# A change to a kernel

A Trainium2 kernel in raw Bass. Each change is traced through the code before it is run; then its result is given, and at the end why.

## The inputs

From the reference program:

~~~python
D_MODEL = 1024
BATCH = 1
SEQ = 512
DEPTH = 2
HEAD_DIM = 64
ROPE_THETA = 10000.0
BLOCK = 128
NORM_EPS = 1e-6
NEG_INF = -1e30
DA_HEADS = D_MODEL // (2 * HEAD_DIM)
DA_QK = DA_HEADS * 2 * HEAD_DIM
DA_V = DA_HEADS * 2 * HEAD_DIM
WINDOW = 128
SW_HEADS = D_MODEL // HEAD_DIM
SW_KV_HEADS = 4
SW_GROUP = SW_HEADS // SW_KV_HEADS
FFN_HIDDEN = ((8 * D_MODEL // 3 + 255) // 256) * 256
N_A = DEPTH // 2
N_B = DEPTH - N_A
GRID_W = 64
CTX_LEN = 256
A_WIDTH = 512
B_WIDTH = 512
A_CONV = 3
B_CONV = 31
AB_IN = 3 * A_WIDTH + 2 * B_WIDTH
AB_OUT = A_WIDTH + B_WIDTH
N_HEADS = 16
N_KV_HEADS = 4
Q_GROUP = N_HEADS // N_KV_HEADS
Q_W = N_HEADS * HEAD_DIM
KV_W = N_KV_HEADS * HEAD_DIM
D_FF = 2816
FFN_CONV = 3
EPS = 1e-6
NEG_INF_2 = -1e30
N_EVEN = (DEPTH + 1) // 2
N_ODD = DEPTH // 2
_drawn_inputs = setup_inputs
def setup_inputs(seed=0):
    out = dict(first_inputs(seed))
    for name, value in second_inputs(seed + 1).items():
        if name != "x":
            out[name + "_2"] = value
    return out
def setup_inputs(seed=0):
    import zlib
    import numpy as np
    out = dict(_drawn_inputs(seed))
    spreads = {}
    factors = {'ffn_norm': 3.273,
     'da_q_norm': 3.487,
     'da_k_norm': 3.353,
     'da_lambda': 3.36,
     'da_subln': 3.102,
     'kv_norm': 8.0,
     'k_norm': 8.0,
     'sw_q_norm': 8.0,
     'sw_sinks': 30.795,
     'ctx_2': 12.54,
     'norm_mix_2': 8.0,
     'norm_ffn_2': 64.0,
     'conv_b_bias_2': 200.0,
     'ln_b_gain_2': 200.0,
     'ln_b_bias_2': 200.0,
     'sinks_2': 8.0,
     'final_norm_2': 24.229,
     'c_ctx_2': 3.214,
     'conv_b_2': 6.582,
     'w_qkv_2': 2.681,
     'w_o_2': 2.706}
    for name, (base, spread) in spreads.items():
        noise = np.random.default_rng([zlib.crc32(name.encode()), seed]).standard_normal(out[name].shape)
        drawn = base * np.exp(spread * noise) if base else spread * noise
        out[name] = __import__('jax').numpy.asarray(drawn.astype(out[name].dtype))
    for name, factor in factors.items():
        out[name] = (out[name] * factor).astype(out[name].dtype)
    return out
~~~

## The kernel

This version passes the check below. Parts that the changes do not touch are left out, as marked.

~~~python
import math
import numpy as np
import concourse.bass as bass
from concourse import mybir
from contextlib import ExitStack
F32 = mybir.dt.float32
F32R = mybir.dt.float32r
BF16 = mybir.dt.bfloat16
I32 = mybir.dt.int32
ALU = mybir.AluOpType
ACT = mybir.ActivationFunctionType
AX = mybir.AxisListType.X
P = 128
D = 1024
KT_D = D // P
# ... lines 16 to 18 left out
HD = 64
EPS = 1e-6
# ... lines 21 to 23 left out
LAMBDA_INIT = 0.8 - 0.6 * math.exp(-0.3 * 0)
# ... lines 25 to 40 left out
def make_plan():
    stages = []
    n = dict(block=0, lin=0, tile=0, gate=0, conv=0, norm=0, hset=0, rms=0, ht=0)
    loads = [0, 0, 0, 0]
    def add(kind, blocks, **kw):
        st = dict(kind=kind, nb=blocks, loads0=list(loads), **{key + "0": v for key, v in n.items()}, **kw)
# ... lines 47 to 52 stand in the diff
        else:
            for s in range(4):
                loads[s] += blocks // 4
            n["lin"] += blocks
        n["tile"] += {"ffn": blocks // 2, "cffn": blocks // 2, "mix_b": blocks}.get(kind, 0)
        n["gate"] += {"ffn": blocks // 2, "cffn": blocks // 2, "mix_a": blocks // 2, "mix_c": blocks // 2}.get(kind, 0)
        n["conv"] += blocks if kind == "cffn" else 0
# ... lines 60 to 73 left out
    def ffn(up_kind, layer, toks, tag, next_toks, gates=None, feed=None):
        t0 = tile = 0
        last_tile, loads = [None] * 4, [0] * 4
        def mod_of(groups, per):
# ... lines 78 to 80 left out
            m = dict(layer=layer, n0=tile, per=per, count=min(per * groups, 48 - tile), before=list(last_tile),
                     loads0=list(loads))
# ... lines 83 to 88 left out
        for part, tiles in enumerate(F_PARTS):
# ... lines 90 to 124 left out
    for st, after in zip(stages, stages[1:]):
# ... lines 126 to 128 left out
    for st, after in zip(ring, ring[1:] + [None]):
        st["after"] = after
    for st, before in zip(ring, [None] + ring[:-1]):
# ... lines 132 to 141 left out
def program(nc, dram, out):
    stages = make_plan()
    stack = ExitStack()
    with stack:
        def sbuf(name, shape, dt=F32, where=stack):
            return where.enter_context(nc.sbuf_tensor(name, shape, dt))
        def sem(name):
            return stack.enter_context(nc.semaphore(name))
        X = sbuf("X", [P, KT_D, ALL])
        w_raw = sbuf("w_raw", [P, 4 * D])
# ... lines 152 to 165 left out
        tok_ms = sbuf("tok_ms", [P, 24])
        tok_r = sbuf("tok_r", [P, 24])
        half = sbuf("half", [P, 24])
        work = sbuf("work", [P, 4 * 832])
        wk = work[:].rearrange("p (a n) -> p a n", a=4)
        trig = sbuf("trig", [P, 2, 4, 32])
        lam_e = sbuf("lam_e", [P, 4])
        neg_lam = sbuf("neg_lam", [P, 1])
# ... lines 174 to 180 stand in the diff
        swa_tab = sbuf("swa_tab", [P, 512])
        neg_sink = sbuf("neg_sink", [P, 2, 16])
        sink_e = sbuf("sink_e", [P, 4])
        sw_sum = sbuf("sw_sum", [P, 4])
        def layout(*items):
            at = ExitStack()
            got = [sbuf(name, shape, dt, at) for name, shape, dt in items]
# ... lines 188 to 201 left out
        _, da_qk, da_v, da_T, o_hi, o_lo, da_osb, da_tab_c, da_tab_s, da_osq, da_aT = layout(
# ... lines 203 to 213 left out
            ("sw_sq", [P, 4, ALL], F32))
        _, second_raw = layout(("second_gap", [P, 16 * D], F32), ("second_raw", [P, 3 * D], F32))
        ang, turns = work[:, 512:640], work[:, 640:768]
# ... lines 217 to 222 stand in the diff
        pb = psum[:].rearrange("p (b n) -> p b n", b=8)
        def ps_lin(s, a=0, b=ALL):
            return psum[:, s * 1024 + a:s * 1024 + b]
        def ps_of(st, s, a=0, b=ALL):
# ... lines 227 to 230 left out
        s_loaded = [sem(f"raw_loaded{s}") for s in range(4)]
        s_hi = sem("w_hi_ready")
        s_lo = sem("w_lo_ready")
# ... lines 234 to 263 left out
        s_modd = sem("mod_summed")
        s_trig = sem("trig_args_ready")
        s_trigd = sem("trig_done")
# ... lines 267 to 274 stand in the diff
                    "krms", "krope", "klo", "rms", "rope", "qlo", "mx", "sinkx", "inv", "vzero", "invw", "osb", "olo", "kpr", "pr", "whi")
# ... lines 276 to 281 stand in the diff
                         if st.get("mod") and st["mod"]["layer"] == 0 and u < st["mod"]["per"]) for u in range(4)]
        MOD_TILES = 48
        def padded(q):
# ... lines 285 to 287 left out
        def vcol(name, i=0):
            o = VEC[name][0]
            return vec[:, o + i:o + i + 1]
# ... lines 291 to 350 left out
        def loads_of(st, b, grp=None):
# ... lines 352 to 356 left out
        def _(sp):
            sp.dma_start(pos_i[:], dram["pos"]).then_inc(s_small, 16)
            sp.dma_start(row[:], dram["row"]).then_inc(s_small, 16)
            sp.dma_start(vec[:, 0:KT_D], dram["vec"][:, 0:KT_D]).then_inc(s_gain, 16)
            for k in range(KT_D):
                sp.dma_start(X[:, k, 0:SEQ], dram["x"][:, k, :]).then_inc(s_xk[k], 16)
                sp.dma_start(w_raw[:, 384 * k:384 * (k + 1)], dram["da_qkv"][0, :, 384 * k:384 * (k + 1)])\
                    .then_inc(s_first[k] if k < 2 else s_xk[k], 16)
            sp.dma_start(vec[:, KT_D:], dram["vec"][:, KT_D:]).then_inc(s_in, 16)
            sp.dma_start(ident[:], dram["ident"]).then_inc(s_in, 16)
            sp.dma_start(masks[:], dram["masks"]).then_inc(s_in, 16)
            sp.dma_start(axial[:], dram["axial"]).then_inc(s_in, 16)
            for c in (slice(0, 3 * D // 2), slice(3 * D // 2, 3 * D)):
                sp.dma_start(second_raw[:, c], dram["da_qkv"][1, :, c]).then_inc(s_loaded[0], 16)
            def load_mod(m, g, slot):
                before = m["before"][slot] if isinstance(g, int) and g == 0 else m["n0"] + m["per"] * (g - 1) + slot
                if before is not None:
                    sp.wait_ge(s_modd, before + (MOD_TILES * m["layer"] + 1))
                sp.dma_start(mod_w[slot], dram["w_mod"][m["per"] * g + (MOD_TILES * m["layer"] + m["n0"] + slot), :, :])\
                  .then_inc(s_modl[slot], 16)
            def load(st, b, bi, wait, ncol_src=None):
                n, raw, _, idx = slot_of(st, b)
                if not (isinstance(wait, int) and wait <= 0):
                    sp.wait_ge(s_lo, wait)
                sp.dma_start(w_raw[:, raw:raw + n], dram[st["w"]][bi, :, :]).then_inc(s_loaded[idx], 16)
            for st in stages:
                if "nb" not in st:
                    continue
# ... lines 385 to 392 stand in the diff
                        same = prev["kind"] in ("kv", "q")
                        load(st, b, b, b0 + b - 1 if same or b >= 2 else b0)
                else:
                    linear = prev is not None and prev["kind"] not in ("heads", "kv", "q")
                    m = st.get("mod")
                    for b in range(4):
                        load(st, b, b, b0 + b - 3 if linear else b0)
                        if m and m["n0"] and b < m["per"]:
                            load_mod(m, 0, b)
                    if m and m["n0"] == 0:
                        sp.wait_ge(s_mm, b0)
                        if m["layer"]:
                            sp.wait_ge(s_modd, MOD_TILES)
                        sp.dma_start(mod_c[:], dram["c"]).then_inc(s_cl, 16)
# ... lines 407 to 419 left out
            for kt in range(KT_D):
                sp.wait_ge(s_ht, 8 * stages[-1]["ht0"] + kt + 1)
                sp.dma_start(out[:, kt, :], X[:, kt, 0:SEQ]).then_inc(s_out, 16)
            sp.wait_ge(s_out, 16 * KT_D)
        @block.gpsimd
        def _(pool):
            pool.wait_ge(s_const, 1)
# ... lines 427 to 433 stand in the diff
                pool.tensor_tensor(ang.rearrange("p (t f) -> p t f", t=4), posf.unsqueeze(2).broadcast_to([P, 4, 32]),
                                   rows("inv_freq").unsqueeze(1).broadcast_to([P, 4, 32]), ALU.mult)
                pool.drain()
                ROUND = 1.5 * 2.0 ** 23
                for period in (2 * math.pi * 4096, 2 * math.pi):
# ... lines 439 to 454 left out
                pool.tensor_scalar(ang, mag, -1.0, math.pi / 2, ALU.mult, ALU.add).then_inc(s_trig, 1)
                pool.drain()
            g_head = g4.rearrange("p (n h f) -> p n h f", n=4, h=2)
# ... lines 458 to 465 stand in the diff
                pool.wait_ge(s_trigd, 1)
            def head_table(t):
                cos = trig[:, 0, t, :].unsqueeze(1).broadcast_to([P, 4, 32])
                sin = trig[:, 1, t, :].unsqueeze(1).broadcast_to([P, 4, 32])
# ... lines 470 to 498 left out
            for st in stages:
                if st["kind"] == "norm":
                    root(0, st["toks"] // P, s_ms, st["rms0"] + 1, s_pw)
                elif st["kind"] == "layernorm":
                    root(0, 6, s_ln["ms"], 1, s_ln["pw"])
                elif st["kind"] == "heads":
                    for n in range(7):
                        if n < 2:
                            head_table(n + 2)
                        root(8 + 4 * (n % 2), 12 + 4 * (n % 2), s_da["rms"], n + 1, s_da["pr"])
                    with pool.Fori(0, 6) as h:
                        for t in range(4):
# ... lines 511 to 520 stand in the diff
                    pool.wait_ge(s_modd, MOD_TILES)
                    rope_tables()
                    pool.wait_ge(s_mm, st["block0"])
                    pool.memset(sw_va, 0.0).then_inc(s_swt["a"]["vzero"], 1)
                elif st["kind"] == "kv" and st["tag"] == "a":
                    for t in range(4):
                        root(8 + 4 * (t % 2), 12 + 4 * (t % 2), s_swt["a"]["krms"], t + 1, s_swt["a"]["kpr"])
                elif st["kind"] == "kv":
                    pool.wait_ge(s_mm, st["block0"])
                    pool.memset(sw_va, 0.0)
                    pool.memset(sw_vb[:], 0.0).then_inc(s_swt["b"]["vzero"], 1)
                elif st["kind"] == "q":
                    S = s_swt[st["tag"]]
                    def widen(m):
# ... lines 535 to 541 stand in the diff
                        if m < 14 and not st["ctx"]:
                            root(q_root(m + 2), q_root(m + 2) + 4, S["rms"], m + 3, S["pr"])
        @block.scalar
        def _(act):
            act.wait_ge(s_const, 1)
            act.activation(ratio[:, 2:3], ones[:, 0:1], ACT.Copy)
# ... lines 548 to 554 left out
            for k in range(KT_D):
                act.wait_ge(s_xk[k], 16 if k < 2 else 32)
                act.activation(hx_hi[:, k, :], X[:, k, 0:SEQ], ACT.Copy, scale=vcol("attn_norm0", k)).then_inc(s_hhi, 1)
                if k < 2:
                    act.wait_ge(s_first[k], 16)
                cols = slice(384 * k, 384 * (k + 1))
                act.activation(w_hi[:, cols], w_raw[:, cols], ACT.Copy).then_inc(s_whi0 if k < KT_D - 1 else s_hi, 1)
                if k >= 3:
                    act.wait_ge(s_acc, k - 1 if k > 3 else 2)
                act.activation(wk[:, SQ_SLOT[k % 3], 0:SEQ], X[:, k, 0:SEQ], ACT.Square).then_inc(s_sq, 1)
# ... lines 565 to 567 left out
            act.wait_ge(s_loaded[0], 32)
            for part in range(3):
                act.activation(w_hi[:, 3 * D + D * part:4 * D + D * part], second_raw[:, D * part:D * part + D], ACT.Copy)\
                   .then_inc(s_whi0 if part < 2 else s_hi, 1)
# ... lines 572 to 578 left out
            def split(st, b, bi, grp=None):
                n, raw, off, idx = slot_of(st, b)
                act.wait_ge(s_loaded[idx], 16 * loads_of(st, b, grp))
# ... lines 582 to 596 left out
            def linear(st, evac):
                nb = st["nb"]
# ... lines 599 to 629 left out
            def evac_resid(st):
                if st["squares"] == ALL:
                    act.wait_ge(s_ctx, 16)
                def f(b, s, i):
# ... lines 634 to 637 left out
                    if st["feed"]:
                        gain = vcol(st["feed"], b) if st["feed"] != "none" else 1.0
                        act.activation(hx_hi[:, b, :], X[:, b, 0:n], ACT.Copy, scale=gain).then_inc(s_hhi, 1)
                    act.activation(wk[:, s % 2, 0:n], X[:, b, 0:n], ACT.Square).then_inc(s_sq, 1)
# ... lines 642 to 657 left out
            def evac_cffn(st):
                toks = st["toks"]
                base = VEC[f"conv_ffn{st['layer']}"][0]
                def f(b, s, i):
# ... lines 662 to 665 left out
                    act.activation(wk[:, s, 0:toks], ps_of(st, s, 0, toks), ACT.Copy,
                                   scale=vec[:, bass.ds(b + col, 1)]).then_inc(s_ctap, 1)
# ... lines 668 to 698 left out
            def layernorm(st):
                for j in range(4):
# ... lines 701 to 703 left out
                    act.activation(wk[:, j % 2, 0:ALL], conv_out[:, j, :], ACT.Square).then_inc(s_ln["sq"], 1)
                    act.drain()
                for j in range(4):
                    act.wait_ge(s_ln["t"], j + 1)
                    act.activation(wk[:, 2 + j % 2, 0:ALL], wk[:, j % 2, 0:ALL], ACT.Silu,
                                   bias=vcol("ln_bias", j)).then_inc(s_ln["s"], 1)
# ... lines 710 to 725 left out
            def heads(st):
                S = s_da
                def evac_proj(n, t, par, first=False):
                    bank = t if first else t % 2
                    root = tok_r[:, t:t + 1]
                    act.wait_ge(S["pj"], n + 1)
                    if first and t == 0:
                        act.wait_ge(s_pw, 1)
# ... lines 734 to 741 stand in the diff
                def turned(n, t, par):
                    act.wait_ge(S["trq"], n + 1)
                    act.activation(da_T[:, par, :].rearrange("p (c n) -> p c n", c=2)[:, :, t * P:(t + 1) * P],
# ... lines 745 to 750 left out
                                   pb[:, 4 + i % 2, 0:(i + 1) * P], ACT.Copy).then_inc(S["ate"], 1)
                def outputs_high(h):
                    act.wait_ge(S["otr"], h + 1)
# ... lines 754 to 764 stand in the diff
                       .then_inc(s_hi if part == 2 else S["whi"], 1)
                def slot(h, par, i, first=False, more=True, new=True):
                    j = 4 * h + i
                    for c in range(2):
                        u = 2 * i + c
                        act.wait_ge(S["mx"], 8 * h + (u + 1))
                        act.activation(work[:, 1024 * (i % 2) + 512 * c:1024 * (i % 2) + 512 * c + (i + 1) * P],
                                       pb[:, 2 + c, 0:(i + 1) * P], ACT.Exp, bias=neg_max[:, u:u + 1],
                                       accum_out=row_sum[:, u:u + 1]).then_inc(S["ex"], 1)
                    if not (first and i == 0):
# ... lines 775 to 784 stand in the diff
                        turned(j + 3, 3, par)
                    elif more:
                        turned(j + 3, i - 1, 1 - par)
                evac_proj(0, 0, 0, first=True)
                evac_proj(1, 1, 0, first=True)
                constants()
                evac_proj(2, 2, 0, first=True)
# ... lines 792 to 817 left out
            def kv(st):
                S = s_swt[st["tag"]]
                nt = 6 if st["ctx"] else 4
                def root(t):
                    return tok_r[:, t:t + 1] if st.get("late") else 1.0
# ... lines 823 to 825 left out
                for n in range(2 * nt):
# ... lines 827 to 832 left out
                    if n < nt:
                        if n >= 2:
                            act.wait_ge(S["krope"], n - 1)
                        act.activation(kv_buf(st, 512 + 256 * (n % 2), 768 + 256 * (n % 2)), pb[:, t, 0:256], ACT.Copy,
                                       scale=root(t))
# ... lines 838 to 840 left out
                    else:
                        at = HD * (2 * t + 1)
                        act.activation(sw_va[:, :, at:at + HD], pb[:, t, 0:P].rearrange("p (g f) -> p g f", g=2), ACT.Copy,
                                       scale=root(t))
                        r = act.activation(sw_vb[:, :, at:at + HD],
                                           pb[:, t, P:2 * P].rearrange("p (g f) -> p g f", g=2), ACT.Copy,
                                           scale=root(t))
# ... lines 848 to 851 left out
            def swa(st):
                S = s_swt[st["tag"]]
                def evac_proj(m):
# ... lines 855 to 857 left out
                    root = 1.0 if st["ctx"] else tok_r[:, m % 4:m % 4 + 1]
# ... lines 859 to 867 left out
                def exps(p, x):
                    hh = HALF_HEADS[p % 2][x]
                    col = 4 * (p // 2 % 4) + hh
                    act.wait_ge(S["mx"], 2 * p + x + 1 if st["ctx"] else p + 1)
                    w0, w1 = span(st, p, x)
                    e = e_slot(st, p, x)
                    root = 1.0 if st["ctx"] else tok_r[:, q_root(p // 2) + hh:q_root(p // 2) + hh + 1]
                    r = act.activation(work[:, e:e + (w1 - w0)], psum[:, w0:w1], ACT.Exp, bias=neg_max[:, col:col + 1],
                                       scale=root, accum_out=row_sum[:, col:col + 1])
# ... lines 877 to 892 left out
                def spread_out(m):
                    act.wait_ge(S["spr"], m + 1)
                    if m:
                        act.wait_ge(S["osb"], m)
                    act.activation(sw_invb[:], pb[:, 5, 256:512], ACT.Copy).then_inc(S["invb"], 1)
                    act.drain()
                def outs(m):
                    g, t = m // 4, m % 4
                    act.wait_ge(S["osb"], m + 1)
# ... lines 902 to 904 left out
                def refill(b, part):
                    n, raw, off, idx = slot_of(st, b)
                    if part == 0:
                        act.wait_ge(s_loaded[idx], 16 * loads_of(st, b))
                        act.wait_ge(s_mm, st["block0"] + b - 1)
                    if st.get("wgain"):
                        for k in range(4 * part, 4 * part + 4):
                            r = act.activation(w_hi[:, off + 256 * k:off + 256 * (k + 1)],
                                               w_raw[:, raw + 256 * k:raw + 256 * (k + 1)], ACT.Copy, scale=vcol(st["wgain"], k))
                    else:
                        r = act.activation(w_hi[:, off + D * part:off + D * (part + 1)],
                                           w_raw[:, raw + D * part:raw + D * (part + 1)], ACT.Copy)
                    r.then_inc(s_hi if part else S["whi"], 1)
                    act.drain()
# ... lines 919 to 924 left out
                for p in range(34):
                    m, half = p // 2, p % 2
# ... lines 927 to 968 left out
        def _(dve):
            def bc(ap, n):
                return ap.unsqueeze(2).broadcast_to([P, ap.shape[1], n])
# ... lines 972 to 977 left out
            dve.memset(ratio[:, 0:1], 0.0).then_inc(s_ev, 4)
            dve.drain()
            dve.memset(ratio[:, 1:2], 0.0).then_inc(s_a, 2)
            dve.drain()
            def means(st):
                nt = st["toks"] // P
                dve.wait_ge(s_ss, st["rms0"] + 1)
                dve.tensor_scalar(tok_ms[:, 0:nt], ps_lin(2, 0, nt), 1.0 / D, EPS, ALU.mult, ALU.add).then_inc(s_ms, 1)
# ... lines 986 to 1000 left out
            dve.tensor_reduce(lam_e[:, 0:2], lam_p.rearrange("p (a n) -> p a n", a=2), AX, ALU.add).then_inc(s_trig, 1)
            dve.drain()
            dve.wait_ge(s_gain, 16)
            for k in range(KT_D):
# ... lines 1005 to 1011 left out
                cols = slice(384 * k, 384 * (k + 1))
# ... lines 1013 to 1019 left out
            for part in range(3):
# ... lines 1021 to 1024 left out
                cols = slice(3 * D + D * part, 4 * D + D * part)
# ... lines 1026 to 1054 left out
            def low_weights(st, off, raw, k):
                cols = slice(off + 256 * k, off + 256 * (k + 1))
                return dve.scalar_tensor_tensor(w_lo[:, cols], w_raw[:, raw + 256 * k:raw + 256 * (k + 1)],
                                                vcol(st["wgain"], k), w_hi[:, cols].bitcast(F32), ALU.mult, ALU.subtract)
            def linear(st, evac):
                nb = st["nb"]
# ... lines 1061 to 1063 left out
                def mod(s, i):
# ... lines 1065 to 1067 left out
                    for c in range(2):
                        r = dve.scalar_tensor_tensor(mod_out[c], mod_w[s].rearrange("p (a n) -> p a n", a=4), 1.0,
                                                     mod_c[:, c, :].rearrange("p (a n) -> p a n", a=4), ALU.mult, ALU.mult,
                                                     accum_out=mods[:, m["layer"], c, bass.ds(m["per"] * i + (m["n0"] + s), 1)])
# ... lines 1072 to 1145 left out
            def low_part(q, src, toks, value, tile=None, hi=a_hi, lo=a_lo):
                dve.wait_ge(s_ahi, value)
# ... lines 1148 to 1305 left out
            def mean_squares(sq, col, n, width, done):
                dve.tensor_reduce(tok_ms[:, col:col + n], sq, AX, ALU.add)
                dve.drain()
                dve.tensor_scalar(tok_ms[:, col:col + n], tok_ms[:, col:col + n], 1.0 / width, EPS, ALU.mult, ALU.add)\
                   .then_inc(done, 1)
                dve.drain()
            def rotate(x, t1, t2, tc, ts, done=None):
# ... lines 1313 to 1318 left out
                if done is not None:
                    r.then_inc(done, 1)
                dve.drain()
            def heads(st):
                S = s_da
                def rope(n, t):
# ... lines 1325 to 1332 stand in the diff
                    dve.wait_ge(S["pr"], n + 1)
                    dve.tensor_tensor(x.rearrange("p (n f) -> p n f", n=4), t1.rearrange("p (n f) -> p n f", n=4),
                                      bc(tok_r[:, 8 + 4 * (t % 2):12 + 4 * (t % 2)], HD), ALU.mult).then_inc(S["rope"], 1)
                    dve.drain()
                def combine(h, par, i):
# ... lines 1338 to 1347 stand in the diff
                    dve.drain()
# ... lines 1349 to 1359 stand in the diff
                    dve.drain()
                def outputs_low(h):
                    dve.wait_ge(S["ohi"], h + 1)
                    dve.scalar_tensor_tensor(o_lo[:, h, :], pb[:, 6, :], sub_gain[:, 0:1], o_hi[:, h, :].bitcast(F32),
                                             ALU.mult, ALU.subtract).then_inc(S["olo"], 1)
                    dve.drain()
                def refill(h, par, part):
                    cols = slice(3 * D * par + D * part, 3 * D * par + D * (part + 1))
                    if part < 2:
                        dve.wait_ge(S["whi"], 2 * h + (part + 1))
                    else:
# ... lines 1371 to 1378 stand in the diff
                    for c in range(2):
                        u = 2 * i + c
                        dve.wait_ge(S["sc"], 8 * h + (u + 1))
                        dve.tensor_reduce(neg_max[:, u:u + 1], pb[:, 2 + c, 0:(i + 1) * P], AX, ALU.max,
                                          negate=True).then_inc(S["mx"], 1)
# ... lines 1384 to 1402 stand in the diff
                dve.wait_ge(s_tabs, 4)
                dve.wait_ge(s_in, 16 * LOADS_IN)
# ... lines 1405 to 1411 stand in the diff
                with dve.Fori(0, 2) as p:
                    for par in (1, 0):
                        for i in range(4):
                            slot(2 * p + (2 - par), par, i)
                for i in range(4):
                    slot(5, 1, i)
                for i in range(4):
                    slot(6, 0, i, new=False)
                    if i in (1, 2):
                        split(st["after"], i - 1, i - 1)
# ... lines 1422 to 1428 stand in the diff
                S = s_swt[st["tag"]]
                nt = 6 if st["ctx"] else 4
                k_tab = kv_tmp[:, 2560:3072]
# ... lines 1432 to 1434 left out
                def k_low(t):
                    dve.wait_ge(S["khi"], t + 1)
                    cols = slice(t * P, (t + 1) * P)
                    dve.tensor_tensor(sw_k[HD:P, :, cols], pb[HD:P, 6 + t % 2, :].rearrange("p (g n) -> p g n", g=4),
                                      sw_k[HD:P, :, cols].bitcast(F32), ALU.subtract).then_inc(S["klo"], 1)
# ... lines 1440 to 1477 left out
            def swa(st):
# ... lines 1479 to 1493 left out
                def doubled(m):
                    if m:
                        dve.wait_ge(S["trq"], m)
                    dve.tensor_tensor(sw_dup[:], twice(t1), twice(t2), ALU.add).then_inc(S["rope"], 1)
# ... lines 1498 to 1503 left out
                def maxima(p):
# ... lines 1505 to 1507 left out
                    if st["ctx"]:
                        for x in range(2):
# ... lines 1510 to 1514 left out
                            dve.tensor_tensor(neg_max[:, c:c + 1], neg_max[:, c:c + 1],
                                              sinks[:, sk + hs[x]:sk + hs[x] + 1], ALU.min).then_inc(S["mx"], 1)
                        dve.drain()
                    else:
# ... lines 1519 to 1524 left out
                        dve.wait_ge(S["pr"], m + 1)
# ... lines 1526 to 1528 left out
                        dve.tensor_tensor(neg_max[:, two], neg_max[:, two], sinks[:, sk + hs[0]:sk + hs[0] + 3:2],
                                          ALU.min).then_inc(S["mx"], 1)
# ... lines 1531 to 1538 left out
                def inverses(m):
                    if m:
                        dve.wait_ge(S["invw"], m)
                    dve.wait_ge(S["ex"], 4 * m + 4 if st["ctx"] else 2 * m + 2)
# ... lines 1543 to 1549 stand in the diff
                    dve.tensor_tensor(sw_osb[:], pb[:, 5, 0:256], sw_invb[:], ALU.mult).then_inc(S["osb"], 1)
                    dve.drain()
                def low_outs(m):
                    g, t = m // 4, m % 4
                    dve.wait_ge(S["ohi"], m + 1)
                    dst = (slice(None), slice(2 * g, 2 * g + 2), slice(t * P, (t + 1) * P))
                    dve.tensor_tensor(o_lo[dst], sw_osb[:].rearrange("p (a n) -> p a n", a=2),
                                      o_hi[dst].bitcast(F32), ALU.subtract).then_inc(S["olo"], 1)
                    dve.drain()
                def refill(b, part):
                    n, raw, off, idx = slot_of(st, b)
                    if part == 0:
                        dve.wait_ge(S["whi"], b - 1)
                    else:
                        dve.wait_ge(s_hi, st["block0"] + b + 1)
                    cols = slice(off + D * part, off + D * (part + 1))
                    if st.get("wgain"):
                        for k in range(4 * part, 4 * part + 4):
                            r = low_weights(st, off, raw, k)
                    else:
                        r = dve.tensor_tensor(w_lo[:, cols], w_raw[:, raw + D * part:raw + D * (part + 1)],
                                              w_hi[:, cols].bitcast(F32), ALU.subtract)
                    if part:
                        r.then_inc(s_lo, 1)
                    dve.drain()
# ... lines 1575 to 1579 left out
                for p in range(35):
                    m, half = p // 2, p % 2
# ... lines 1582 to 1620 left out
        def _(pe):
# ... lines 1622 to 1626 left out
            def spread(st_toks, done):
# ... lines 1628 to 1630 left out
                r.then_inc(done, 1)
# ... lines 1632 to 1664 left out
            def start(st, b):
                pe.wait_ge(s_lo, b + (st["block0"] + 1))
                pe.wait_ge(s_ev, b + (st["lin0"] + 1))
            def operand(st, k):
# ... lines 1669 to 1672 left out
                elif st["before"]["kind"] == "heads":
                    pe.wait_ge(s_da["olo"], k + 1)
                elif k == 0:
                    pe.wait_ge(s_swt[st["before"]["tag"]]["olo"], 16)
# ... lines 1677 to 1709 left out
            def heads(st):
                S = s_da
                def project(n, t, par, h):
                    if t == 0:
                        pe.wait_ge(s_lo, h + (st["block0"] + 1))
# ... lines 1715 to 1724 left out
                def turn_qk(n, t):
                    pe.wait_ge(S["rope"], n + 1)
# ... lines 1727 to 1746 left out
                def turn(j, i):
                    pe.wait_ge(S["comb"], j + 1)
# ... lines 1749 to 1761 left out
                def turn_outputs(h):
                    pe.wait_ge(S["osc"], h + 1)
# ... lines 1764 to 1879 left out
            def swa(st):
# ... lines 1881 to 1988 left out
                for p in range(33):
                    m, half = p // 2, p % 2
# ... lines 1991 to 2028 left out
def kernel(**inputs):
# ... lines 2030 to 2034 left out
    def blocks(w, tiles, k0=0, k=KT_D):
# ... lines 2036 to 2040 left out
    dram = {}
# ... lines 2042 to 2057 left out
    inv = 1.0 / (np.float32(10000.0) ** (np.arange(0, HD, 2, dtype=np.float32) / np.float32(HD)))
# ... lines 2059 to 2070 left out
    scale = np.float32(HD ** -0.5)
# ... lines 2072 to 2100 left out
    for name, value in dram.items():
# ... lines 2102 to 2107 left out
~~~

## The check

Each version is built for the chip and then run in the instruction-level simulator with its race detector on. The run must end, and the outputs must be finite and agree with the reference within bounds. A version can fail by a data race, a semaphore race, a deadlock, NaN or inf, wrong values, a read of memory that it has not written, or a refusal by the build. The simulator fills memory that was never written with NaN and refuses most reads of bytes that still belong to an earlier tile. The race detector takes semaphore waits and drains, with what follows from them, as order. Queue order serves between TensorE's matmuls and transposes, except in the row-tile case below; on another engine it does not order a compute instruction's write after an earlier compute instruction's read, whatever the distance. It also counts as data races, when nothing orders them, two engines on one PSUM bank and 32-partition quadrant, reads included; two matmuls from different row tiles of one tiling mode into one bank and quadrant; and two Pool instructions in which different Q7 cores both read or both write the same 16 partitions, the cores being counted from each operand's start partition. A wait on an engine's compute instruction covers its earlier compute instructions. Most reads of SBUF or PSUM bytes last written under another tensor's name are refused, padding included.

## Change 1, to the kernel above

~~~diff
--- before.py
+++ after.py
@@ -47,6 +47,8 @@
         n["block"] += blocks
         if kind == "heads":
             loads[0] += blocks
+            loads[1] += blocks - 2
+            loads[2] += blocks - 2
         elif kind in ("kv", "q"):
             loads[0] += blocks // 2
             loads[2] += blocks // 2
@@ -174,7 +176,8 @@
         sub_gain = sbuf("sub_gain", [P, 1])
         row_sum = sbuf("row_sum", [P, 16])
         neg_max = sbuf("neg_max", [P, 16])
-        inv0 = sbuf("inv0", [P, 8])
+        inv0 = sbuf("inv0", [P, 2, 4, 2])
+        out_eps = sbuf("out_eps", [P, 4])
         ratio = sbuf("ratio", [P, 4])
         sw_vb = sbuf("sw_vb", [P, 2, 13 * HD])
         inv_wide = sbuf("inv_wide", [P, 4, HD])
@@ -217,6 +220,7 @@
         mag, trig_t, posf = work[:, 1344:1472], work[:, 1472:1600], work[:, 1600:1604]
         lam_p = work[:, 2176:2304]
         g4, g4_neg = work[:, 3072:3328], mag
+        head_sq = sw_vb[:, :, 0:4 * (HD + 1)].rearrange("p a (n f) -> p a n f", n=4)
         _, sw_va = layout(("va_gap", [P, 12 * D], F32), ("sw_va", [P, 2, 4 * D], F32))
         sw_va = sw_va[:, :, 3 * D:3 * D + 13 * HD]
         psum = stack.enter_context(nc.psum_tensor("psum", [P, 8 * 512], F32))
@@ -267,8 +271,8 @@
         s_ln = {k: sem(f"ln_{k}") for k in ("conv", "mu", "cent", "sq", "ss", "ms", "pw", "rb", "t", "s")}
         names = ("pj", "trq", "sc", "tra", "av", "otr",
                  "pje", "qte", "ex", "ate", "osq", "ohi",
-                 "rms", "rope", "mx", "comb", "osb", "oms", "osc", "olo",
-                 "pr", "por", "whi")
+                 "rms", "rope", "mx", "comb", "osb", "osc", "olo",
+                 "pr", "por", "whi", "wlo")
         s_da = {k: sem(f"da_{k}") for k in names}
         sw_names = ("kpj", "ktr", "pj", "trq", "sc", "tre", "av", "spr",
                     "kpe", "khi", "pje", "rot", "qhi", "ex", "ete", "invb", "ohi", "sinke",
@@ -276,6 +280,7 @@
         only_a = ("krms", "kpr", "rms", "pr")
         s_swt = {t: {k: sem(f"sw{t}_{k}") for k in sw_names if t == "a" or k not in only_a}
                  for t in ("a", "b")}
+        FIRST_REFILL, REFILL = ((), (0,), (1,), (2,)), ((0, 1), (), (), (2,))
         LOADS_IN = 4
         SQ_SLOT = (0, 1, 3)
         LOADS_MOD = [sum(-(-(st["mod"]["count"] - u) // st["mod"]["per"]) for st in stages
@@ -385,8 +390,18 @@
                 b0, nb = st["block0"], st["nb"]
                 prev = st["before"]
                 if st["kind"] == "heads":
-                    with sp.Fori(2, nb) as i:
-                        load(st, 0, i, i + b0)
+                    def load_part(bi, part):
+                        cols = slice(D * part, D * (part + 1))
+                        sp.dma_start(w_raw[:, cols], dram[st["w"]][bi, :, cols]).then_inc(s_loaded[part], 16)
+                    sp.wait_ge(s_lo, b0 + 1)
+                    for part in range(3):
+                        load_part(2, part)
+                    with sp.Fori(3, nb) as i:
+                        for part in range(2):
+                            sp.wait_ge(s_da["wlo"], 2 * i + (part - 5))
+                            load_part(i, part)
+                        sp.wait_ge(s_lo, i + b0)
+                        load_part(i, 2)
                     sp.dma_start(X[:, :, SEQ:ALL], dram["ctx"]).then_inc(s_ctx, 16)
                 elif st["kind"] in ("kv", "q"):
                     for b in range(nb):
@@ -427,7 +442,14 @@
             def root(a, b, ready, value, done):
                 pool.wait_ge(ready, value)
                 pool.tensor_tensor(tok_r[:, a:b], tok_ms[:, a:b], half[:, a:b], ALU.pow).then_inc(done, 1)
+            def root_of_sum(a, b, ready, value, done):
+                pool.wait_ge(ready, value)
+                pool.tensor_tensor(tok_ms[:, a:b], tok_ms[:, a:b], out_eps[:], ALU.add)
+                pool.drain()
+                pool.tensor_tensor(tok_r[:, a:b], tok_ms[:, a:b], half[:, a:b], ALU.pow).then_inc(done, 1)
             def angles():
+                pool.memset(head_sq[:, :, :, HD:HD + 1], HD * EPS)
+                pool.memset(out_eps[:], P * EPS)
                 pool.wait_ge(s_small, 32)
                 pool.tensor_copy(posf, pos_i[:])
                 pool.drain()
@@ -458,8 +480,8 @@
             g_head_neg = g4_neg.rearrange("p (n f) -> p n f", n=4)
             def head_gains():
                 gains_qk = rows("da_qk_norm")
-                pool.tensor_scalar(g4[:, 0:128], gains_qk[:, 0:128], HD ** -0.5, None, ALU.mult)
-                pool.tensor_copy(g4[:, 128:256], gains_qk[:, 128:256])
+                pool.tensor_scalar(g4[:, 0:128], gains_qk[:, 0:128], 1.0, None, ALU.mult)
+                pool.tensor_scalar(g4[:, 128:256], gains_qk[:, 128:256], HD ** 0.5, None, ALU.mult)
                 pool.drain()
                 pool.tensor_scalar(g_head_neg, g_head[:, :, 1, :], -1.0, None, ALU.mult)
                 pool.drain()
@@ -511,10 +533,10 @@
                             n = t + 7
                             root(8 + 4 * (n % 2), 12 + 4 * (n % 2), s_da["rms"], 4 * h + (n + 1), s_da["pr"])
                             if t == 1:
-                                root(16, 20, s_da["oms"], h + 1, s_da["por"])
+                                root_of_sum(16, 20, s_da["osq"], h + 1, s_da["por"])
                     root(12, 16, s_da["rms"], 32, s_da["pr"])
-                    root(16, 20, s_da["oms"], 7, s_da["por"])
-                    root(16, 20, s_da["oms"], 8, s_da["por"])
+                    root_of_sum(16, 20, s_da["osq"], 7, s_da["por"])
+                    root_of_sum(16, 20, s_da["osq"], 8, s_da["por"])
                     rope_gains()
                     pool.memset(sw_vb[:], 0.0)
                 elif st.get("w") == "fup0_2":
@@ -535,7 +557,7 @@
                         if m:
                             pool.wait_ge(S["spr"], m)
                         pool.wait_ge(S["inv"], m + 1)
-                        pool.tensor_copy(inv_wide[:], inv0[:, 0:4].unsqueeze(2).broadcast_to([P, 4, HD])).then_inc(S["invw"], 1)
+                        pool.tensor_copy(inv_wide[:], inv0[:, 0, 0:2, :].rearrange("p a c -> p (a c)").unsqueeze(2).broadcast_to([P, 4, HD])).then_inc(S["invw"], 1)
                     for m in range(-2, 17):
                         if m >= 1:
                             widen(m - 1)
@@ -734,8 +756,8 @@
                     act.activation(da_qk[:, t, :], pb[:, bank, 0:256], ACT.Copy, scale=root)
                     if not (isinstance(n, int) and n < 2):
                         act.wait_ge(S["rms"], n - 1)
-                    act.activation(work[:, 2048 + 256 * (t % 2):2304 + 256 * (t % 2)], pb[:, bank, 0:256], ACT.Square,
-                                   scale=root)
+                    act.activation(head_sq[:, t % 2, :, 0:HD], pb[:, bank, 0:256].rearrange("p (n f) -> p n f", n=4),
+                                   ACT.Square, scale=root)
                     if t == 0 and not (isinstance(n, int) and n < 8):
                         act.wait_ge(S["av"], n - 4)
                     act.activation(da_v[:, par, t, :], pb[:, bank, 256:384], ACT.Copy, scale=root).then_inc(S["pje"], 1)
@@ -754,11 +776,13 @@
                     act.activation(o_hi[:, h, :], pb[:, 6, :], ACT.Copy, scale=sub_gain[:, 0:1]).then_inc(S["ohi"], 1)
                 def output_squares(h):
                     act.wait_ge(S["osb"], h + 1)
-                    act.activation(da_osq[:], da_osb[:].rearrange("p t e -> p (t e)"), ACT.Square)\
-                       .then_inc(S["osq"], 1)
+                    for t in range(4):
+                        r = act.activation(da_osq[:, t * P:(t + 1) * P], da_osb[:, t, :], ACT.Square,
+                                           accum_out=tok_ms[:, 16 + t:17 + t])
+                    r.then_inc(S["osq"], 1)
                 def refill(h, par, part):
+                    act.wait_ge(s_loaded[part], 16 * (h + (st["loads0"][part] + (1 if part else 3))))
                     if part == 0:
-                        act.wait_ge(s_loaded[0], 16 * (h + (st["loads0"][0] + 3)))
                         act.wait_ge(s_mm, h + (st["block0"] + 1))
                     cols = slice(3 * D * par + D * part, 3 * D * par + D * (part + 1))
                     act.activation(w_hi[:, cols], w_raw[:, D * part:D * (part + 1)], ACT.Copy)\
@@ -775,10 +799,11 @@
                         weights(j - 1, (i - 1) % 4)
                     if i == 1 and not first:
                         output_squares(h - 1)
-                    if i and new:
-                        refill(h, par, i - 1)
                     if i == 3 and not first:
                         outputs_high(h - 1)
+                    if new:
+                        for part in (FIRST_REFILL if first else REFILL)[i]:
+                            refill(h, par, part)
                     if more:
                         evac_proj(j + 4, i, 1 - par)
                     if i == 0:
@@ -1325,8 +1350,8 @@
                     t1, t2 = work[:, 2560:2816], work[:, 2816:3072]
                     x = da_qk[:, t, :]
                     dve.wait_ge(S["pje"], n + 1)
-                    mean_squares(work[:, 2048 + 256 * (t % 2):2304 + 256 * (t % 2)].rearrange("p (n f) -> p n f", n=4),
-                                 8 + 4 * (t % 2), 4, HD, S["rms"])
+                    dve.tensor_reduce(tok_ms[:, 8 + 4 * (t % 2):12 + 4 * (t % 2)],
+                                      head_sq[:, t % 2], AX, ALU.add).then_inc(S["rms"], 1)
                     rotate(x, t1, t2, da_tab_c[:, t], da_tab_s[:, t])
                     dve.tensor_tensor(t1, t1, t2, ALU.add)
                     dve.drain()
@@ -1338,10 +1363,9 @@
                     e0 = work[:, 1024 * (i % 2):1024 * (i % 2) + (i + 1) * P]
                     e1 = work[:, 1024 * (i % 2) + 512:1024 * (i % 2) + 512 + (i + 1) * P]
                     dve.wait_ge(S["ex"], 8 * h + (2 * i + 2))
-                    dve.reciprocal(ratio[:, i:i + 1], row_sum[:, 2 * i + 1:2 * i + 2])
-                    dve.reciprocal(inv0[:, 4 * par + i:4 * par + i + 1], row_sum[:, 2 * i:2 * i + 1])
-                    dve.drain()
-                    dve.scalar_tensor_tensor(ratio[:, i:i + 1], ratio[:, i:i + 1], row_sum[:, 2 * i:2 * i + 1],
+                    dve.reciprocal(inv0[:, par, i, :], row_sum[:, 2 * i:2 * i + 2])
+                    dve.drain()
+                    dve.scalar_tensor_tensor(ratio[:, i:i + 1], inv0[:, par, i, 1:2], row_sum[:, 2 * i:2 * i + 1],
                                              neg_lam[:], ALU.mult, ALU.mult)
                     dve.drain()
                     dve.scalar_tensor_tensor(e0, e1, ratio[:, i:i + 1], e0, ALU.mult, ALU.add).then_inc(S["comb"], 1)
@@ -1349,11 +1373,8 @@
                 def outputs(h, par):
                     dve.wait_ge(S["av"], 4 * h + 4)
                     dve.tensor_tensor(da_osb[:], pb[:, 7, :].rearrange("p (t e) -> p t e", t=4),
-                                      bc(inv0[:, 4 * par:4 * par + 4], P), ALU.mult).then_inc(S["osb"], 1)
-                    dve.drain()
-                def output_means(h):
-                    dve.wait_ge(S["osq"], h + 1)
-                    mean_squares(da_osq[:].rearrange("p (t e) -> p t e", t=4), 16, 4, P, S["oms"])
+                                      bc(inv0[:, par, :, 0], P), ALU.mult).then_inc(S["osb"], 1)
+                    dve.drain()
                 def output_norm(h):
                     dve.wait_ge(S["por"], h + 1)
                     dve.tensor_tensor(da_osb[:], da_osb[:], bc(tok_r[:, 16:20], P), ALU.mult).then_inc(S["osc"], 1)
@@ -1371,8 +1392,7 @@
                         dve.wait_ge(s_hi, h + (st["block0"] + 3))
                     r = dve.tensor_tensor(w_lo[:, cols], w_raw[:, D * part:D * (part + 1)], w_hi[:, cols].bitcast(F32),
                                           ALU.subtract)
-                    if part == 2:
-                        r.then_inc(s_lo, 1)
+                    r.then_inc(s_lo if part == 2 else S["wlo"], 1)
                     dve.drain()
                 def slot(h, par, i, first=False, more=True, new=True):
                     j = 4 * h + i
@@ -1384,19 +1404,18 @@
                     dve.drain()
                     if i == 1 and not first:
                         outputs(h - 1, 1 - par)
-                    if i == 2 and not first:
-                        output_norm(h - 1)
                     if i == 0:
                         rope(j + 3, 3)
                     elif more:
                         rope(j + 3, i - 1)
-                    combine(h, par, i)
-                    if i == 1 and not first:
-                        output_means(h - 1)
-                    if i and new:
-                        refill(h, par, i - 1)
+                    if i == 2 and not first:
+                        output_norm(h - 1)
                     if i == 3 and not first:
                         outputs_low(h - 1)
+                    combine(h, par, i)
+                    if new:
+                        for part in (FIRST_REFILL if first else REFILL)[i]:
+                            refill(h, par, part)
                 for t in range(3):
                     dve.wait_ge(s_tabs, t + 1)
                     rope(t, t)
@@ -1405,7 +1424,7 @@
                 dve.wait_ge(s_trigd, 2)
                 dve.tensor_scalar(neg_lam[:], lam_e[:, 3:4], lam_e[:, 2:3], LAMBDA_INIT, ALU.subtract, ALU.subtract)
                 dve.drain()
-                dve.tensor_scalar(sub_gain[:], vcol("subln"), 1.0 - LAMBDA_INIT, None, ALU.mult)
+                dve.tensor_scalar(sub_gain[:], vcol("subln"), (1.0 - LAMBDA_INIT) * math.sqrt(P), None, ALU.mult)
                 dve.drain()
                 for i in range(4):
                     slot(0, 0, i, first=True)
@@ -1422,7 +1441,6 @@
                 for i in range(4):
                     slot(7, 1, i, more=False, new=False)
                 outputs(7, 1)
-                output_means(7)
                 output_norm(7)
                 outputs_low(7)
             def kv(st):
@@ -1543,7 +1561,7 @@
                     dve.wait_ge(S["sinke"], m + 1)
                     dve.tensor_tensor(sw_sum[:], row_sum[:, 4 * (m % 4):4 * (m % 4) + 4], sink_e[:], ALU.add)
                     dve.drain()
-                    dve.reciprocal(inv0[:, 0:4], sw_sum[:]).then_inc(S["inv"], 1)
+                    dve.reciprocal(inv0[:, 0, 0:2, :].rearrange("p a c -> p (a c)"), sw_sum[:]).then_inc(S["inv"], 1)
                     dve.drain()
                 def outputs(m):
                     dve.wait_ge(S["invb"], m + 1)
~~~

### Trace

1. Hunks in order.
 - `make_plan`: heads now add 6 to `loads[1]` and `loads[2]`.
 - `inv0` becomes [P,2,4,2], and `out_eps` is new.
 - `head_sq` is a view of `sw_vb`, 4×65 columns per half.
 - `oms` goes, `wlo` comes, and the `REFILL` tables are added.
 - SP loads the heads' weights in three parts on `s_loaded[0..2]`, and block 2 is gated by `s_lo` at `b0 + 1`.
 - Pool: `root_of_sum`, the eps memsets, changed q/k gains, and a new view in `widen`.
 - ACT: squares into `head_sq`, output squares with `accum_out`, per-part load waits, reordered slot.
 - DVE: rope sums, one reciprocal of two columns, no `output_means`, `wlo` increments, reordered slot, `sub_gain` scaled by sqrt(P), `inv0` views.

2. Load counts. Heads have 8 blocks. `s_loaded[0]` gets two increments of 16 from `second_raw` and six from parts 0, so 8. `s_loaded[1]` and `s_loaded[2]` get six each, matching `blocks - 2`. The ACT refill waits at h=0 for 48, 16, 16; at h=3 for 96, 64, 64; at h=5 for 128, 96, 96. The totals agree with the plan.

3. Overwriting of `w_raw`. Block 0 fills columns 0 to 3071 in eight pieces of 384. Block 1 lies in `second_raw`. PE's `pe.wait_ge(s_lo, h + (st["block0"] + 1))` shows that `s_lo` 1 means block 0 is split. Is a wait for 1 enough for the bytes? DVE's low split subtracts `w_hi`, so it follows ACT's high copy; both readers of `w_raw` are done. The bytes are covered, as far as the left-out lines 1013 to 1019 follow that protocol.

4. What else did the old gate of 2 order? The old loop ran `load(st, 0, i, i + b0)` from i=2, waiting for `s_lo` ≥ 2. Value 2 needs block 1's low split, which needs ACT's high copy of `second_raw`, which sits after `act.wait_ge(s_loaded[0], 32)`. So the third increment of `s_loaded[0]` could not be issued before that wait had passed.

5. Now the new gate: `sp.wait_ge(s_lo, b0 + 1)` and then `load_part(2, 0)` with `.then_inc(s_loaded[0], 16)`. ACT's order is the k loop to k=7 (`s_hi` 1), lines 565 to 567 left out, then the wait for 32. `s_lo` 1 depends on `s_hi` 1, on `s_gain` and on block 0's loads, all before ACT's wait. Could it depend on the `second_raw` DMAs some other way? The printed SP lines only issue those two DMAs; no SP wait follows them before this gate. The printed DVE lines turn to block 1 only in their later `for part in range(3)`. No printed line gives the missing order.

6. Semaphore values. Let the first `second_raw` half have landed: 16. Block 0 is split, `s_lo` is 1, and SP issues block 2 part 0. Its increments can arrive while part of the second half is outstanding, and the count can reach 32. ACT's wait passes, and ACT reads columns 1536 to 3071 of `second_raw`, which may be unwritten. Does sharing the SP queue order them? The Trainium skill's page "DMA: Bandwidth & Descriptors" states that completion is not FIFO per issuing engine, and that two DMAs in flight sharing one semaphore can satisfy a wait early, as engines' partial increments mix. The queue does not close it. The increment at `load_part(2, 0)` and the wait for 32 are unordered.

7. Remaining SP loads. At i=3 the part 0 wait is `wlo` 1, part 1 is 2, part 2 is `s_lo` 3; at i=5 they are 5, 6, 5; at i=7 they are 9, 10, 7. Each follows the DVE read of that part in refill h=i-3, which followed ACT's wait on the previous load. These reuse their semaphores safely. Parts 1 and 2 of block 2 start from zero on their own semaphores.

8. Refill order. h=0 does parts 0, 1, 2 at i=1, 2, 3; later heads do 0 and 1 at i=0 and 2 at i=3. At h=1 ACT waits for `s_mm` 2; block 1's last projection feeds `evac_proj(7)` in slot 0, i=3, so it comes earlier. `whi` and `wlo` each count two per head, in the same order on both engines.

9. `head_sq`. Pool writes the eps columns at the start of `angles`; DVE reduces 65 columns per group, the sum of squares plus 64·EPS. The first rope waits for `s_tabs`, whose left-out Pool work uses the angles. Dropping 1/64 multiplies the root by 1/8: q's gain goes from 1/8 to 1 and k's from 1 to 8, both matching. The later `pool.memset(sw_vb[:], 0.0)` follows the `rms` 32 wait.

10. Output norm. `accum_out` gives each token's sum into `tok_ms` 16 to 19, Pool adds 128·EPS behind `osq`, drains and takes the root; `sub_gain` carries sqrt(128). The next head's accumulation follows `osb`, and DVE produced that after `por`, so the reuse is ordered. `inv0[:, par, i, :]` supplies both reciprocals, with a drain before the ratio.

11. Slot moves. `outputs_low(h-1)` now precedes `combine(h, par, 3)`. Could ACT's `otr` wait need that combine through PE? The PE slot order is left out, so this stays open. It is not needed for the finding.

12. Forecast: the arithmetic and refill counts hold. The earliest fault is the lowered gate in step 6, present in the dependency graph on every schedule: block 2's increment can meet ACT's wait for 32. The possible stale or unwritten read of `second_raw` is its consequence, and a slot deadlock is only a possibility. A semaphore race is the expected first failure.

Verdict before the run: it fails with a semaphore race (chance of passing: 8 in 100).

### Result

The version failed with a semaphore race.

~~~text
SemaphoreRace: SP (I-78) increments semaphore 101:raw_loaded0 from 32 to 48 and is not ordered after Activation (I-1801)'s wait for it >= 32, which can be met by SP (I-75) (incremented it to 16), SP (I-76) (incremented it to 32) and also by SP (I-76) (incremented it to 32) and this update: on hardware the wait may pass after either.
~~~

## Trying a fix

Step 6 found it: `load_part(2, 0)` is SP (I-78), taking `raw_loaded0` from 32 to 48, while Activation (I-1801) waits for 32. The two `second_raw` loads are I-75 and I-76. The repair must order I-78 after both counted increments, without restoring the old `s_lo` gate.

~~~diff
--- before.py
+++ after.py
@@ -395,4 +395,5 @@
                         sp.dma_start(w_raw[:, cols], dram[st["w"]][bi, :, cols]).then_inc(s_loaded[part], 16)
                     sp.wait_ge(s_lo, b0 + 1)
+                    sp.wait_ge(s_loaded[0], 32)
                     for part in range(3):
                         load_part(2, part)
~~~

SP now issues block 2 only once both `second_raw` halves have landed, so its increment follows every increment that Activation's wait counts. No count or space total changes. Nothing that lands the two halves needs block 2, so the new wait closes no cycle. The remaining risk is a hidden fault in the slot moves, chiefly `outputs_low` before `combine` at i = 3 against the left-out PE order; it weighs moderately. Chance of passing: 82 in 100.

The patched version passed the check.

The run confirms that one wait on `s_loaded[0]` removes the reported race and that no further fault stops the check; the patched version was not run on a chip. The patch cures the fault. It gives up overlap of block 2's load with the `second_raw` loads, for parts 1 and 2 too, which use other semaphores. "The repair must order I-78 after both counted increments" is too strict: order after ACT's wait for 32 would also serve.

## Why change 1 failed

An increment that a wait for at least a count did not count is safe when it is ordered after the wait, or after the increments that the wait counted; the message faults one ordered after neither. The older loop had the first kind of order, through `load(st, 0, i, i + b0)` starting at `i = 2`: block 1's low split comes after ACT's high copy of it, which follows the wait.

The Trainium skill's page "DMA: Bandwidth & Descriptors" backs the hazard, so a chip could copy stale or unwritten bytes of `second_raw` as weights. The failing version was not run on one.

The trace in hindsight. The forecast was right. Step 6 decided it, on steps 4 and 5, and these three hold. Step 6 pairs the first half with the new load, while the message names the second half with it; either pair makes 32.

Recounted: refill waits of 48, 16, 16 at h=0 and 128, 96, 96 at h=5; `wlo` gates 1 and 2 at i=3, 9 and 10 at i=7.

Steps 3 and 4 rested on left-out DVE lines, and step 9 on left-out `s_tabs` work. Step 11 left a slot deadlock open because PE's order is not printed; the patched version keeps that slot order and passed, so in the simulator it does not deadlock.

To carry over. When a change lowers the semaphore value that gates a DMA, check whether the old value also kept that DMA's increment behind an earlier wait on the same completion semaphore, or behind the increments which that wait counts. As long as the DMA keeps that semaphore and the wait does not count its increment, one of the two orders must remain, and sharing one issuing queue supplies neither.
